# A change to a kernel

A Trainium2 kernel in Tile. Each change is traced through the code before it is run; then its result is given, and at the end why.

## The inputs

From the reference program:

~~~python
D_MODEL = 1024
BATCH = 1
SEQ = 256
DEPTH = 1
GRID_W = 64
CTX_LEN = 256
NA_HEADS = 8
NA_HEAD_DIM = 64
NA_WIDTH = NA_HEADS * NA_HEAD_DIM
WIN_H = 8
WIN_W = 16
NA_KEY_COLS = 2 * WIN_W
ML_HEADS = 4
ML_QK_DIM = 64
ML_V_DIM = 128
ML_QK_WIDTH = ML_HEADS * ML_QK_DIM
ML_WIDTH = ML_HEADS * ML_V_DIM
ML_CHUNK = 64
GATE_SOFTCAP = 15.0
ROPE_BASE = 10000.0
N_EXPERTS = 32
TOP_K = 4
D_EXPERT = D_MODEL
SWIGLU_ALPHA = 1.702
SWIGLU_LIMIT = 7.0
EXPERT_BLOCK = 128
NORM_EPS = 1e-6
NEG_INF = -1e30
CTX_SPLITS = (NA_WIDTH, NA_WIDTH, ML_QK_WIDTH, ML_WIDTH, 4 * ML_HEADS)
LAT_SPLITS = (NA_WIDTH, ML_QK_WIDTH, ML_WIDTH, D_MODEL, D_MODEL)
IN_SPLITS = CTX_SPLITS + LAT_SPLITS
N_CTX_COLS = 2 * NA_WIDTH + ML_QK_WIDTH + ML_WIDTH + 4 * ML_HEADS
N_IN_COLS = N_CTX_COLS + NA_WIDTH + ML_QK_WIDTH + ML_WIDTH + 2 * D_MODEL
DEPTH_2 = 2
CONV_DIM = 512
CONV_WIDTH = 3
RET_HEADS = 4
RET_HEAD_DIM = 128
RET_DIM = RET_HEADS * RET_HEAD_DIM
GLA_HEADS = 4
GLA_KEY_HEAD_DIM = 64
def setup_inputs(seed=0):
    out = dict(first_inputs(seed))
    for name, value in second_inputs(seed + 1).items():
        if name != "x":
            out[name + "_2"] = value
    return out
def setup_inputs(seed=0):
    import zlib
    import numpy as np
    out = dict(_drawn_inputs(seed))
    spreads = {}
    factors = {'g_ffn_post': 3.817, 'b_gate': 8.0, 'b_lin': 8.0, 'b_down': 8.0, 'gla_b_a_2': 3.249}
    for name, (base, spread) in spreads.items():
        noise = np.random.default_rng([zlib.crc32(name.encode()), seed]).standard_normal(out[name].shape)
        drawn = base * np.exp(spread * noise) if base else spread * noise
        out[name] = __import__('jax').numpy.asarray(drawn.astype(out[name].dtype))
    for name, factor in factors.items():
        out[name] = (out[name] * factor).astype(out[name].dtype)
    return out
~~~

## The kernel

This version passes the check below. Parts that the changes do not touch are left out, as marked.

~~~python
from contextlib import ExitStack
import numpy as np
import concourse.bass as bass
import concourse.tile as tile
from concourse import mybir
F32 = mybir.dt.float32
F32R = mybir.dt.float32r
BF16 = mybir.dt.bfloat16
I32 = mybir.dt.int32
U8 = mybir.dt.uint8
AF = mybir.ActivationFunctionType
ALU = mybir.AluOpType
AX = mybir.AxisListType
PSUM = bass.MemoryType.PSUM
P = 128
T = 256
D = 1024
# ... lines 18 to 20 left out
class Weights:
    def __init__(self, k, ahead):
        self.k, self.ahead = k, ahead
        self.items = []
        self.out = {}
        self.loaded = 0
        self.released = 0
        self.tiles = {}
        self.halves = []
        self.nsplit = 0
# ... lines 31 to 36 stand in the diff
        self.items.append((ap, split, pool or "raw"))
        if split:
            kk = ap.shape[1]
            for h in range(2):
                self.halves.append((i, h * kk // 2, kk // 2))
    def load(self):
        k = self.k
        while self.loaded < len(self.items) and not self.paused:
# ... lines 45 to 48 left out
            a, b = ap.shape[1], int(np.prod(ap.shape[2:]))
# ... lines 50 to 68 left out
    def borrow(self):
# ... lines 70 to 74 left out
        self.lent.append(t)
# ... lines 76 to 79 left out
    def split(self, upto, after=()):
        k, nc = self.k, self.k.nc
        n_new = 0
        while self.nsplit <= min(upto, len(self.halves) - 1):
            i, k0, kk = self.halves[self.nsplit]
            if i != self.released:
                break
            raw = self.take()
            n = raw.shape[2]
            hi = k.hl.tile([P, kk, n], F32R, tag="hi", name="hi")
            lo = k.hl.tile([P, kk, n], F32R, tag="lo", name="lo")
            with ExitStack() as order:
                for ins in after[min(len(after) - 1, n_new)] if after else ():
                    order.enter_context(k.tc.issue_after(ins))
                nc.scalar.activation(hi, raw[:, k0:k0 + kk, :], AF.Copy)
                nc.vector.tensor_tensor(lo, raw[:, k0:k0 + kk, :], hi.bitcast(F32), op=ALU.subtract)
            self.made[self.nsplit] = (hi, lo, kk, n)
            if k0 > 0:
                self.release()
            self.nsplit += 1
            n_new += 1
    def half(self):
        self.split(self.nused + self.ahead)
        r = self.made.pop(self.nused)
# ... lines 104 to 110 stand in the diff
class Kit:
    def __init__(self, ctx, tc, d, raw_bufs=4, ahead=2):
        self.ctx, self.tc, self.nc, self.d = ctx, tc, tc.nc, d
        self.const = ctx.enter_context(tc.tile_pool(name="const", bufs=1))
        self.psa = ctx.enter_context(tc.tile_pool(name="psa", bufs=2, space=PSUM))
        self.psb = ctx.enter_context(tc.tile_pool(name="psb", bufs=4, space=PSUM))
        self.pools = {"raw": (ctx.enter_context(tc.tile_pool(name="raw", bufs=raw_bufs)), raw_bufs)}
        self.small = ctx.enter_context(tc.tile_pool(name="small", bufs=4))
        self.hl = None
        self.w = Weights(self, ahead)
# ... lines 121 to 124 left out
    def pb(self, name="pb"):
        return self.psb.tile([P, 512], F32, tag="b", name=name)
    def mm(self, out, l, r, start, stop, skip=False):
        return self.nc.tensor.matmul(out, l, r, start=start, stop=stop, skip_group_check=skip)
# ... lines 129 to 142 left out
    def tok_half(self, ps, xh, xl, k0, half, tbs=(0, 1), first=False, last=False):
        hi, lo, kk, n = half
        for j in range(kk):
            for tb in tbs:
                s = slice(tb * P, tb * P + P)
# ... lines 148 to 151 left out
                for o, out in enumerate(outs):
                    c = slice(o * w, o * w + w)
                    self.mm(out, h, hi[:, j, c], f, False)
                    self.mm(out, h, lo[:, j, c], False, False)
                for o, out in enumerate(outs):
                    c = slice(o * w, o * w + w)
                    self.mm(out, l, hi[:, j, c], False, e)
    def feat_half(self, ps, xh, xl, k0, half, first=False, last=False):
        hi, lo, kk, n = half
        for j in range(kk):
            h, l = xh[:, k0 + j, :], xl[:, k0 + j, :]
            for c in range(n // P):
                s = slice(c * P, c * P + P)
                f, e = first and j == 0 and c == 0, last and j == kk - 1
                self.mm(ps[:, c, :], hi[:, j, s], h, f, False, skip=True)
                self.mm(ps[:, c, :], hi[:, j, s], l, False, False, skip=True)
                self.mm(ps[:, c, :], lo[:, j, s], h, False, e, skip=True)
    def tok_unit(self, xh, xl, nh=4):
        ps = self.pa("t")
# ... lines 171 to 179 left out
    def feat_unit(self, xh, xl, bank):
        ps = bank.rearrange("p (c t) -> p c t", c=2)
# ... lines 182 to 189 left out
    def rstd(self, ssq, n, cols=1):
        nc = self.nc
        ms = self.small.tile([P, cols], F32, tag="ms", name="ms")
        nc.vector.tensor_scalar(ms, ssq, 1.0 / n, EPS, op0=ALU.mult, op1=ALU.add)
        r = self.small.tile([P, cols], F32, tag="rs", name="rs")
        nc.gpsimd.tensor_tensor(r, ms, self.mhalf.to_broadcast([P, cols]), op=ALU.pow)
        return r
    def junk(self):
        return self.sc2.tile([P, 512], F32, tag="junk", name="junk", bufs=1)
# ... lines 199 to 207 left out
    def rms_rows(self, xs, junk):
        ssq = self.small.tile([P, 1], F32, tag="ssq", name="ssq")
        self.nc.scalar.activation(junk, xs, AF.Square, accum_out=ssq)
        return self.rstd(ssq, D)
    def split_to(self, hi, lo, src):
        a = self.nc.scalar.activation(hi, src, AF.Copy)
        b = self.nc.vector.tensor_tensor(lo, src, hi.bitcast(F32), op=ALU.subtract)
        return [a.ins, b.ins]
    def transpose4(self, name, src):
        pt = self.pb(name)
# ... lines 218 to 220 left out
def tables():
    f = np.float32
    i = np.arange(P)
    ident = np.eye(P, dtype=f)
    t = np.arange(T)
    tri = (t[None, :] >= i[:, None]).astype(f)
    dk = 128
    log_g = np.log(1.0 - 2.0 ** (-5.0 - np.arange(4)))
    diff = t[None, :] - i[:, None]
    decay = np.where(diff[None] >= 0, np.exp(log_g[:, None, None] * np.maximum(diff, 0)[None]), 0.0) * dk ** -0.5
    decay = np.ascontiguousarray(decay.transpose(1, 0, 2)).astype(f)
    half = 64
    freq = np.power(f(10000.0), -np.arange(half, dtype=f) / f(half)).astype(f)
# ... lines 234 to 240 stand in the diff
    ang = np.stack([(tok // 64).astype(f)[:, None] * inv, (tok % 64).astype(f)[:, None] * inv], 1)
    cos1 = np.repeat(np.cos(ang)[:, :, None, :], 2, 2)
    sin1 = np.stack([-np.sin(ang), np.sin(ang)], 2)
    rope = np.concatenate([cos1.reshape(2, P, 64), sin1.reshape(2, P, 64)], 0).astype(f)
    qc = 63 - i % 64
    kc = np.arange(64)
    cs = np.clip(qc - 8, 0, 48)
    window = np.where((kc[None] >= cs[:, None]) & (kc[None] < cs[:, None] + 16), 0.0, -1e30).astype(f)
    le = i[:, None] <= i[None, :]
    causal = np.where(np.stack([le, le.T], 1), 0.0, -1e30).astype(f)
# ... lines 251 to 257 stand in the diff
    it = c.tile([P, P + 2], F32, name="ident")
    nc.sync.dma_start(it, d["c_ident"])
    k.ident, k.sel = it[:, 0:P], it[:, P:P + 2]
    k.mhalf = c.tile([P, 1], F32, name="mhalf")
    nc.vector.memset(k.mhalf, -0.5)
    nc.scalar.activation(c.tile([P, 1], F32, name="warm"), k.mhalf, AF.Sigmoid)
def load_rest(k):
    nc, d, c = k.nc, k.d, k.const
    k.tri = c.tile([P, T], F32, name="tri")
    nc.sync.dma_start(k.tri, d["c_tri"])
    e = k.m1.tile([P, 576], F32, name="early")
    nc.sync.dma_start(e, d["c_early"])
    k.cos1 = e[:, 0:128].rearrange("p (b n) -> p b n", b=2)
    k.sin1 = e[:, 128:256].rearrange("p (b f a i) -> p b f a i", b=2, f=2, a=2)
    k.window = e[:, 256:320]
# ... lines 273 to 293 stand in the diff
NEG = -1e30
def weights1(d):
    ada = d["w_ada"][0]
    w_in = d["w_in"][0]
    def cond(i):
        if i < 4:
# ... lines 300 to 321 left out
def block1(k, x, ctx_in, free, ready):
    nc, d, m1, m1e = k.nc, k.d, k.m1, k.m1e
    st = {}
    bg = lambda g: (k.bg.append(g), g)[1]
    v = m1.tile([P, 100], F32, name="v1cols")
    off = {}
    def vectors(names, r0):
# ... lines 329 to 336 left out
        def finish():
            pt = k.pb("vT")
# ... lines 339 to 342 left out
    nc.sync.dma_start(ctx_in, d["ctx"][0].rearrange("(b p) d -> p b d", p=P))
# ... lines 344 to 346 left out
    nc.sync.dma_start(k.bgt, d["b_mlstm_gates"].rearrange("o k h -> o (k h)").to_broadcast([P, 16]))
# ... lines 348 to 355 left out
    for name, src in (("x", x), ("c", ctx_in)):
        xT = m1e.tile([P, 8, T], F32, tag="na_k" if name == "x" else "na_v", name="xnT")
        for tb in range(2):
            junk = k.scr.tile([P, D], F32, tag="s4", name="junk")
            rs = k.rms_rows(src[:, tb, :], junk)
            xn = k.scr.tile([P, D], F32, tag="s4", name="xn")
# ... lines 362 to 373 left out
    def cond(i):
        pm = k.pb("ada")
        for u in range(2):
            w = k.w.take()
            for j in range(4):
                k.mm(pm[32 * j:32 * j + 32, :], sc[:, 4 * u + j, :], w[:, j, :], u == 0, u == 1)
# ... lines 380 to 383 left out
        pt = k.pb("mT")
        for c in range(4):
            k.mm(pt[:, n * c:n * c + n], ms[:, c * P:c * P + P], k.sel[:, 0:n], True, True)
        if i < 4:
            b = b_ada[:, 0:16].rearrange("p (w c) -> p w c", w=2)[:, :, 2 * i:2 * i + 2].unsqueeze(3).to_broadcast([P, 2, 2, 2])
# ... lines 389 to 394 left out
    def modulate(q):
        sA = k.small.tile([P, 2, 2], F32, tag="sA", name="sA")
        g = col("g_mix_pre")[:, 2 * q:2 * q + 2].unsqueeze(2).to_broadcast([P, 2, 2])
        nc.vector.scalar_tensor_tensor(sA, mod[:, 1, 2 * q:2 * q + 2, :], 1.0, g, op0=ALU.add, op1=ALU.mult)
        for name, (hi, lo), w in (("x", hx, 0), ("c", hc, 1)):
# ... lines 400 to 407 left out
            s = (slice(None), slice(2 * q, 2 * q + 2))
# ... lines 409 to 431 left out
        ps = k.pa("u")
# ... lines 433 to 446 left out
        for tb in range(2):
# ... lines 448 to 537 left out
    ps = unit2(512)
# ... lines 539 to 546 left out
    ps = unit2(256)
# ... lines 548 to 551 left out
    def mlstm():
# ... lines 553 to 602 left out
        for tb in range(2):
            sq = k.sc2.tile([P, 4, P], F32, tag="s2", name="sq")
# ... lines 605 to 614 left out
        for tb in range(2):
# ... lines 616 to 628 left out
        ps = k.feat_unit(hx[0], hx[1], pt[:, i, :])
# ... lines 630 to 632 left out
    for i in range(2):
        pt = k.pa("ak")
        k.mid = lambda: cond(7 + i)
        for j in range(2):
            half = k.w.half()
            k.middle(j == 0)
            for b, (hi, lo) in enumerate((hx, hc)):
# ... lines 640 to 651 left out
    def na_bias(c):
        bt = m1e.tile([P, 2, 6, 64], F32, tag="bias", name="bias", bufs=2)
        src = d["rpb"]
        for par in range(2):
            for h in range(2):
                base = (2 * c + h) * 465 + (4 + par) * 31 + 15 - 63
                ap = bass.AP(src.tensor, src.offset + base, [[1, 64], [31, 6], [1, 64]])
                nc.sync.dma_start(bt[64 * par:64 * par + 64, h], ap)
        b2 = bt.rearrange("p h r c -> p (h r) c")
        nc.gpsimd.tensor_tensor(b2, b2, k.window.unsqueeze(1).to_broadcast([P, 12, 64]), op=ALU.add)
        return bt
    def attention():
        bt = na_bias(0)
        for c in range(4):
            pT = [m1e.tile([P, 4, T], F32, tag="w4", name="pT", bufs=2) for _ in range(2)]
            nb = None
            for qt in range(2):
                t = slice(qt * P, qt * P + P)
                ps = [k.pb("as"), k.pb("as")]
                for par in range(2):
                    q = slice(64 * par, 64 * par + 64)
                    k.mm(ps[par], aq[q, c, t], ak[q, c, :], True, True)
                pr = []
                for par in range(2):
                    loc = ps[par][:, 0:T].rearrange("p (r c) -> p r c", r=4)
                    nc.vector.tensor_tensor(loc, loc, bt[:, par, 2 - 2 * qt:6 - 2 * qt, :], op=ALU.add)
                    mx = k.small.tile([P, 1], F32, tag="mx", name="mx")
                    nc.vector.tensor_reduce(mx, ps[par], axis=AX.X, op=ALU.max, negate=True)
                    p = m1e.tile([P, 512], F32, tag="r2", name="p", bufs=4)
                    den = k.small.tile([P, 1], F32, tag="pd", name="pd")
                    nc.scalar.activation(p, ps[par], AF.Exp, bias=mx, accum_out=den)
                    nc.vector.reciprocal(den, den)
                    nc.vector.tensor_scalar(p, p, den, None, op0=ALU.mult)
                    pr.append(p)
                yield
                for par in range(2):
                    pt = k.transpose4("pT", pr[par])
                    if par:
                        nc.vector.tensor_copy(pT[par][:, :, t][:, :, ::-1], pt)
                    else:
                        nc.scalar.copy(pT[par][:, :, t][:, :, ::-1], pt)
# ... lines 693 to 695 left out
            po = k.pb("ao")
            for b in range(4):
                for par in range(2):
                    k.mm(po[64 * par:64 * par + 64, 0:T], av[:, b, (2 * c + par) * 64:(2 * c + par) * 64 + 64], pT[par][:, b, :], b == 0, b == 3)
# ... lines 700 to 703 left out
    merged = m1.tile([P, 2, D], F32, tag="v1", name="merged")
    om = st["om"]
    for h in range(2):
        k.mid = lambda: cond(10 + h)
        ps = unit2(512)
        sg = m1.tile([P, 2, 512], F32, tag="so", name="sg")
        nc.scalar.activation(sg, ps, AF.Sigmoid)
        ps = k.tok_unit(om[0], om[1], 2)
        nc.vector.tensor_tensor(merged[:, :, h * 512:h * 512 + 512], sg, ps, op=ALU.mult)
    sgs = []
    for h in range(2):
        ps = unit2(512)
        sg = m1.tile([P, 2, 512], F32, tag="hm" if h else "ml_kT", name="sga")
        nc.scalar.activation(sg, ps, AF.Sigmoid)
        sgs.append(sg)
# ... lines 719 to 723 left out
    def m_T(h):
        for tb in range(2):
            pt = k.transpose4("mTp", merged[:, tb, 512 * h:512 * h + 512])
            s = (slice(None), slice(4 * h, 4 * h + 4), slice(tb * P, tb * P + P))
            k.split_to(mT[0][s], mT[1][s], pt)
            yield
    def gain(n, c0, dst, dg):
        gv = k.small.tile([P, 8], F32, tag="gv", name="gv")
        nc.vector.tensor_tensor(gv, mod2[:, c0:c0 + 8], col(n), op=ALU.mult)
        nc.vector.tensor_tensor(dg, k.ident.unsqueeze(1).to_broadcast([P, 8, P]), gv.unsqueeze(2).to_broadcast([P, 8, P]), op=ALU.mult)
        def product():
            for h in range(2):
                ps = k.pb("gain")
                k.mm(ps, k.tri[:, P:T], dg[:, 4 * h:4 * h + 4, :].rearrange("p a b -> p (a b)"), True, True)
# ... lines 738 to 740 left out
    gain("g_mix_post", 0, gm, k.scr.tile([P, 8, P], F32, tag="s4", name="dg"))()
    one = k.small.tile([P, 1], F32, tag="one", name="one")
    nc.scalar.activation(one, gm[:, 0:1], AF.Exp, scale=0.0)
    for h in range(2):
        ps = k.tok_unit(oT[0], oT[1], 2)
        nc.vector.tensor_tensor(sgs[h], sgs[h], ps, op=ALU.mult)
        mh = merged[:, :, h * 512:h * 512 + 512]
# ... lines 748 to 750 left out
    gain_f = gain("g_ffn_post", 24, k.gf, m1.tile([P, 8, P], F32, tag="ml_kT", name="dgf"))
# ... lines 752 to 763 left out
    for tb in range(2):
# ... lines 765 to 767 left out
        if tb:
            ins = ready(0)
            with k.tc.issue_after(ins):
                gain_f()
        norms(k, accs[tb], gm, x[:, tb, :])
    ready(1)
def norms(k, ps, gain, xs, tb=0, g=None, pair=None):
    nc = k.nc
# ... lines 776 to 784 stand in the diff
        nc.vector.scalar_tensor_tensor(xs[:, c], u[:, c], rs, xs[:, c], op0=ALU.mult, op1=ALU.add)
        if pair:
            sq = nc.scalar.activation(k.junk(), xs[:, c], AF.Square, accum_out=s[:, h:h + 1])
    if not pair:
        return
    rs = k.rstd2(s)
    xg = []
    for c in cols:
        t = k.sc2.tile([P, 512], F32, tag="s2", name="xg")
        ins = nc.vector.scalar_tensor_tensor(t, xs[:, c], rs, g[:, c], op0=ALU.mult, op1=ALU.mult)
        xg.append(t)
    chain = [ins.ins, sq.ins]
    def transposes():
        for h in range(2):
            q = (slice(None), slice(4 * h, 4 * h + 4), slice(tb * P, tb * P + P))
# ... lines 800 to 802 left out
NE = 32
CAP = 64
def weights_moe(d):
    def blocks(w):
        return [w[2 * i * P:2 * i * P + 2 * P, :].rearrange("(k p) n -> p k n", p=P) for i in range(4)]
    wg, wl, wd = d["w_gate"][0], d["w_lin"][0], d["w_down"][0]
    out = []
    for e in range(NE):
        out += blocks(wg[e]) + blocks(wl[e])
        if e:
            out += blocks(wd[e - 1])
    return out + blocks(wd[NE - 1])
# ... lines 815 to 821 left out
def setup_moe(k, mc):
# ... lines 823 to 826 left out
    nc.sync.dma_start(br, d["b_router"][0:1, :].to_broadcast([P, NE]))
# ... lines 828 to 830 left out
    nc.vector.tensor_tensor(k.wr, wr, k.fA.unsqueeze(2).to_broadcast([P, 8, NE]), op=ALU.mult)
    pl = k.pb("cB")
    for c in range(8):
        k.mm(pl[:, 0:NE], k.fB[:, c:c + 1].to_broadcast([P, P]), wr[:, c, :], c == 0, c == 7)
# ... lines 835 to 837 left out
    nc.vector.tensor_copy(k.bsel, k.bself)
    out = []
    for n in ("b_gate", "b_lin"):
        b = k.scr.tile([96, D], F32, tag="s4", name="b3")
# ... lines 842 to 851 left out
        out.append(b3)
    k.bg_, k.bl_ = out
class Router:
# ... lines 855 to 863 left out
        self.sums = {}
    def transposed(self, tb, xs, xT):
        k, nc = self.k, self.k.nc
        s = k.small.tile([P, 2], F32, tag="ssq2", name="ssq2")
        for q in range(2):
            h = slice(512 * q, 512 * q + 512)
            pt = k.transpose4("hT", xs[:, h])
            nc.vector.tensor_copy(xT[:, 4 * q:4 * q + 4, :], pt)
            nc.scalar.activation(k.junk(), xs[:, h], AF.Square, accum_out=s[:, q:q + 1])
        pl = k.pb("lg")
        for c in range(8):
            ins = k.mm(pl[:, 0:NE], xT[:, c, :], k.wr[:, c, :], c == 0, c == 7)
        self.sums[tb] = s, pl
        return ins.ins
# ... lines 878 to 890 left out
        for tb in range(2):
# ... lines 892 to 900 left out
    def places(self):
        k, nc = self.k, self.k.nc
        mask = self.mask
        pr = k.pb("rk")
        ones = k.tri[:, P:T]
        k.mm(pr[:, 0:32], k.tri[:, 0:P], mask[:, 0, :], True, True)
        k.mm(pr[:, 32:64], ones, mask[:, 0, :], True, False)
        k.mm(pr[:, 32:64], k.tri[:, 0:P], mask[:, 1, :], False, True)
        nc.vector.tensor_tensor(self.rank, mask, pr[:, 0:64].rearrange("p (b e) -> p b e", b=2), op=ALU.mult)
    def counts(self):
        k, nc = self.k, self.k.nc
        pr = k.pb("cnt")
        ones = k.tri[:, P:T]
        for tb in range(2):
            k.mm(pr[:, 0:32], ones, self.mask[:, tb, :], tb == 0, tb == 1)
# ... lines 916 to 929 left out
def moe(k, me, x, ro, sg, sb, between, pauses):
# ... lines 931 to 934 left out
        for tb in range(2):
# ... lines 936 to 941 left out
    def onehots(g):
        oh = me.tile([P, 2, 4, CAP], F32, tag="oh", name="oh", bufs=2)
        ow = k.scr.tile([P, 2, 4, 2, CAP], F32, tag="s4", name="ow")
        xg = me.tile([P, 8, 4 * CAP], F32, tag="xg", name="xg", bufs=2)
        step = gather(k, xg, x, oh.rearrange("p b e s -> p b (e s)"), sg, sb, 4 * CAP)
        def places(lo, hi):
            sh = [P, 2, hi - lo, CAP]
# ... lines 949 to 969 left out
        ps = k.pb(name)
# ... lines 971 to 990 left out
        ps = product(lambda c: aT[:, c % 4, c // 4, :], "dn", pause=pause)
# ... lines 992 to 995 left out
        for tb in range(2):
# ... lines 997 to 1003 left out
    def ahead(q):
# ... lines 1005 to 1096 left out
        for tb in range(2):
# ... lines 1098 to 1105 left out
        for tb in range(2):
# ... lines 1107 to 1131 left out
        ps = product("w_down", lambda c: aT[:, c % 4, c // 4, :])
        nc.scalar.activation(tb_, ps, AF.Copy)
        for tb in range(2):
# ... lines 1135 to 1140 left out
for _n, _s in (("cu", 512), ("cb", 512), ("cc", 512), ("rq", 512), ("rk", 512), ("rv", 512), ("rg", 512),
               ("gq", 256), ("gk", 256), ("gv", 512), ("gr", 512), ("ga", 16),
# ... lines 1143 to 1145 left out
def weights2(d, l):
# ... lines 1147 to 1158 left out
    out += feat_in("gq") + feat_in("gk") + tok_in("gv")
# ... lines 1160 to 1169 left out
    for i in range(nf):
        out += [feat(g, i * 256), feat(u, i * 256)]
        if i:
            out.append(down[i - 1])
    out.append(down[nf - 1])
    return out
def setup2(k, me):
# ... lines 1177 to 1181 left out
    for l in range(2):
# ... lines 1183 to 1190 left out
        k.off2.append(off)
    pt = k.pb("rowsT")
# ... lines 1193 to 1195 left out
    tmp = k.scr.tile([P, 4, 2, 64], F32, tag="s4", name="angles")
# ... lines 1197 to 1200 left out
    ang = tmp[:, 0]
    for b in range(2):
        nc.vector.tensor_scalar(ang[:, b, :], k.freq2, pos[:, b:b + 1], None, op0=ALU.mult)
    k.cos2 = c.tile([P, 2, 64], F32, name="cos2")
    k.sin2 = c.tile([P, 2, 2, 64], F32, name="sin2")
    two_pi = 2.0 * np.pi
    c1 = 6.28125
    c2 = float((np.float32(two_pi - c1).view(np.uint32) & np.uint32(0xFFFFF000)).view(np.float32))
    c3 = float(np.float32(two_pi - c1 - c2))
    lim = float(np.float32(3.1415925))
    for shift, out in ((0.0, k.sin2[:, :, 1, :]), (0.25, k.cos2)):
        n_i = k.sc2.tile([P, 2, 64], I32, tag="s2", name="n_i")
        nc.vector.tensor_scalar(n_i, ang, 1.0 / two_pi, shift, op0=ALU.mult, op1=ALU.add)
        n_f = tmp[:, 1]
        nc.vector.tensor_copy(n_f, n_i)
        rr = tmp[:, 2]
# ... lines 1217 to 1219 left out
        if shift:
            nc.vector.tensor_scalar(rr, rr, np.pi / 2, None, op0=ALU.add)
# ... lines 1222 to 1226 left out
def layer2(k, l, x, hT, last):
    nc, d, mx = k.nc, k.d, k.mx
    off, cols = k.off2[l], k.cols2
    (hh, hl), chain, tr = hT
    st = {}
    wga = mx.tile([P, 8, 32], F32, tag="wga", name="wga")
    nc.gpsimd.memset(wga, 0.0)
    wa2 = mx.tile([P, 256], F32, tag="wa2", name="wa2")
# ... lines 1235 to 1238 left out
    ba = mx.tile([P, 256], F32, tag="ba", name="ba")
    nc.sync.dma_start(ba, d["gla_b_a_2"][l:l + 1, :].to_broadcast([P, 256]))
    npost = mx.tile([P, D], F32, tag="npost", name="npost")
    nc.sync.dma_start(npost, d["norm_mix_post_2"][l:l + 1, :].to_broadcast([P, D]))
    gpre = mx.tile([P, D], F32, tag="gpre", name="gpre")
    nc.sync.dma_start(gpre, d["norm_ffn_pre_2"][l:l + 1, :].to_broadcast([P, D]))
    def rotate(ps, name):
        for tb in range(2):
            qs = mx.tile([P, 4, 2, 64], F32, tag="q2d", name="qs", bufs=2)
            nc.scalar.activation(qs, ps[:, tb, :].rearrange("p (h a f) -> p h a f", h=4, a=2), AF.Copy)
            ro = mx.tile([P, 4, 2, 64], F32, tag="q2e", name="ro", bufs=2)
            for a in range(2):
                nc.gpsimd.tensor_tensor(ro[:, :, a, :], qs[:, :, 1 - a, :],
                                        k.sin2[:, tb, a, :].unsqueeze(1).to_broadcast([P, 4, 64]), op=ALU.mult)
            q8 = qs.rearrange("p h a f -> p (h a) f")
            nc.vector.tensor_tensor(q8, q8, k.cos2[:, tb, :].unsqueeze(1).to_broadcast([P, 8, 64]), op=ALU.mult)
            nc.vector.tensor_tensor(qs, qs, ro, op=ALU.add)
            st[name, tb] = qs
    def heads_T(name, dst, tag):
        t = mx.tile([P, 4, T], F32, tag=tag, name=dst)
        yield
        for tb in range(2):
# ... lines 1261 to 1264 left out
    def copy_tok(ps, tag):
        t = mx.tile([P, 2, 512], F32, tag=tag, name=tag)
        nc.scalar.activation(t, ps, AF.Copy)
        return t
    def pv(S, v, name):
        py = [k.pb(name), k.pb(name)]
        for h in range(4):
            o = slice(h * P, h * P + P)
            s00, s01, s11 = S(h)
            k.mm(py[0][:, o], s00, v[:, 0, o], True, True)
            k.mm(py[1][:, o], s01, v[:, 0, o], True, False)
            k.mm(py[1][:, o], s11, v[:, 1, o], False, True)
        return py
# ... lines 1278 to 1288 stand in the diff
            if h % 2:
                yield
        py = pv(lambda h: (S[h][:, 0:P], S[h][:, P:T], S[h][:, T:T + P]), rv, "ry")
        for tb in range(2):
            y = mx.tile([P, 512], F32, tag="y", name="yr", bufs=2)
            p4 = py[tb].rearrange("p (h v) -> p h v", h=4)
# ... lines 1295 to 1298 left out
            nc.vector.tensor_tensor(y.rearrange("p (h v) -> p h v", h=4), p4, m2.unsqueeze(2).to_broadcast([P, 4, P]), op=ALU.subtract)
            st["yb", tb] = y
        yield
    def gla_gate():
        pg = k.pb("ga")
        n = 0
        for i in range(2):
            for src in (hh, hl):
                for j in range(4):
# ... lines 1308 to 1326 stand in the diff
        pg = k.pb("GT")
        for c in range(2):
            o = 256 * c
            k.mm(pg[:, o:o + 256], la[:, 0, c * P:c * P + P], k.tri, True, False)
            k.mm(pg[:, o + P:o + 256], la[:, 1, c * P:c * P + P], k.tri[:, 0:P], False, True)
        GT = mx.tile([P, 2, T], F32, tag="GT", name="GT")
# ... lines 1333 to 1335 left out
    def gla_chain():
        gq, gk, gv, GT = st["gq"], st["gk"], st["gv"], st["GT"]
        S = mx.tile([P, 2, 4, P], F32, tag="q4a", name="gS")
        So = mx.tile([P, 2, 2, P], F32, tag="q2o", name="gSo")
        def z_level(n):
# ... lines 1341 to 1344 left out
            df = mx.tile([P, 2, T], F32, tag="q2d", name="df", bufs=2)
            d4 = v(df)
            nc.gpsimd.tensor_tensor(d4, g4, g4[:, :, m - 1:m].to_broadcast([P, 2 * T // n, n]), op=ALU.subtract)
            nc.scalar.activation(d4[:, :, 0:m], d4[:, :, 0:m], AF.Exp, scale=-1.0 / 16.0)
            nc.scalar.activation(d4[:, :, m:n], d4[:, :, m:n], AF.Exp, scale=1.0 / 16.0)
            z = mx.tile([P, 2, T], F32, tag="q2e", name="zl", bufs=2)
            z4 = v(z)
# ... lines 1352 to 1370 stand in the diff
        for i, n in enumerate(LEVELS):
            zn = z_level(LEVELS[i + 1]) if i + 1 < len(LEVELS) else None
            if n == T:
                ps = [k.pb("go"), k.pb("go")]
                for c in range(2):
                    for par in range(2):
                        q = slice(64 * par, 64 * par + 64)
                        k.mm(ps[par][:, c * P:c * P + P], z[q, c, 0:P], z[q, c, P:T], True, True)
# ... lines 1379 to 1388 stand in the diff
            yield
        py = pv(lambda h: (S[:, h % 2, h // 2 * 2, :], So[:, h % 2, h // 2, :], S[:, h % 2, h // 2 * 2 + 1, :]), gv, "gy")
        for tb in range(2):
            y = mx.tile([P, 512], F32, tag="y", name="yg", bufs=2)
            nc.scalar.activation(y, py[tb], AF.Copy)
            st["yc", tb] = y
        yield
    def finish(name, sz, gcol, pair):
        yh, yl = pair
        for tb in range(2):
            y = st[name, tb]
            y4 = y.rearrange("p (h v) -> p h v", h=4)
            sq = k.sc2.tile([P, 4, P], F32, tag="s2", name="sq")
            nc.scalar.activation(sq, y4, AF.Square)
            s2 = k.small.tile([P, 4], F32, tag="hs", name="hs")
            nc.vector.tensor_reduce(s2, sq, axis=AX.X, op=ALU.add)
            rs = k.rstd(s2, P, 4)
            nc.vector.tensor_tensor(y4, y4, rs.unsqueeze(2).to_broadcast([P, 4, P]), op=ALU.mult)
# ... lines 1407 to 1409 left out
        for tb in range(2):
            pt = k.transpose4("yT", st.pop((name, tb)))
            yT = k.sc2.tile([P, 4, P], F32, tag="s2", name="yT")
            nc.vector.tensor_tensor(yT, pt, gcol.unsqueeze(2).to_broadcast([P, 4, P]), op=ALU.mult)
            s = (slice(None), slice(None), slice(tb * P, tb * P + P))
# ... lines 1415 to 1417 left out
    def y_pair():
        return (mx.tile([P, 4, T], F32R, tag="yh", name="yh"), mx.tile([P, 4, T], F32R, tag="yl", name="yl"))
    def bg(g):
        k.bg.append(g)
        return g
    hv = k.w.hold(4, chain)
    ps = k.pa("t")
    for tb in range(2):
        if tb:
            tr()
        for i in range(4):
            k.tok_half({tb: [ps[:, tb, :]]}, hh, hl, 2 * i, hv[i], tbs=(tb,), first=i == 0, last=i == 3)
    rotate(ps, "rq")
    g = bg(heads_T("rq", "qT", "q4a"))
    ps = k.tok_unit(hh, hl)
# ... lines 1433 to 1435 left out
    ps = k.tok_unit(hh, hl)
# ... lines 1437 to 1439 left out
    zc = mx.tile([P, 4, T + 2], F32, tag="sg", name="zc")
    nc.gpsimd.memset(zc[:, :, 0:2], 0.0)
    for step in range(3):
        pt = k.pa("cv")
        if step == 2:
            ya = y_pair()
        for i in range(2):
            ps = k.feat_unit(hh, hl, pt[:, i, :])
            z2 = zc[:, 2 * i:2 * i + 2, 2:]
            if step == 0:
                nc.scalar.activation(z2, ps, AF.Copy)
            elif step == 1:
                nc.vector.tensor_tensor(z2, z2, ps, op=ALU.mult)
            else:
# ... lines 1454 to 1460 stand in the diff
                    nc.vector.tensor_tensor(cv, cv, ps[:, c, :], op=ALU.mult)
                    k.split_to(ya[0][:, j, :], ya[1][:, j, :], cv)
    k.drain(g_ret)
    g = bg(gla_gate())
    gqk = mx.tile([P, 2, 2, T], F32, tag="q4b", name="gqk")
    pt = k.pa("gqk")
    nc.scalar.activation(gqk[:, 0], k.feat_unit(hh, hl, pt[:, 0, :]), AF.Copy, scale=0.125)
    nc.scalar.activation(gqk[:, 1], k.feat_unit(hh, hl, pt[:, 1, :]), AF.Copy)
    st["gq"], st["gk"] = gqk[:, 0], gqk[:, 1]
    ps = k.tok_unit(hh, hl)
# ... lines 1471 to 1473 left out
    merged = mx.tile([P, 2, D], F32, tag="merged", name="merged")
    def gated(pair, first=False, wait=None, between=None):
        yh, yl = pair
        for h in range(2):
            ps = k.tok_unit(hh, hl)
            sg = mx.tile([P, 2, 512], F32, tag="sg", name="sg")
# ... lines 1480 to 1483 left out
            m = merged[:, :, h * 512:h * 512 + 512]
# ... lines 1485 to 1491 left out
    def silu_unit():
        ps = k.tok_unit(hh, hl)
        sz = mx.tile([P, 2, 512], F32, tag="sz", name="sz")
        nc.scalar.activation(sz, ps, AF.Sigmoid)
        nc.vector.tensor_tensor(sz, sz, ps, op=ALU.mult)
# ... lines 1497 to 1501 left out
    g = bg(finish("yb", sz, cols[:, o:o + 4], yb))
    gated(yb, wait=g)
# ... lines 1504 to 1507 left out
    g = bg(finish("yc", sz, cols[:, o:o + 4], yc))
    mT = x_pair(k, "mT")
    def m_T(h):
        for tb in range(2):
            pt = k.transpose4("mTp", merged[:, tb, 512 * h:512 * h + 512])
            s = (slice(None), slice(4 * h, 4 * h + 4), slice(tb * P, tb * P + P))
            k.split_to(mT[0][s], mT[1][s], pt)
            yield
    gated(yc, wait=g, between=lambda: bg(m_T(0)))
# ... lines 1517 to 1527 left out
    for tb in range(2):
# ... lines 1529 to 1532 left out
        if tb == 0:
            chain = tr()
    fpost = mx.tile([P, D], F32, tag="npost", name="fpost")
    nc.sync.dma_start(fpost, d["norm_ffn_post_2"][l:l + 1, :].to_broadcast([P, D]))
    if last is None:
        nc.sync.dma_start(gpre, d["norm_mix_pre_2"][l + 1:l + 2, :].to_broadcast([P, D]))
    nf = d["w_ffn_gate_2"].shape[2] // 256
# ... lines 1540 to 1546 stand in the diff
        nc.vector.tensor_tensor(fs, fs, pg, op=ALU.mult)
        nc.vector.tensor_tensor(fs, fs, pu, op=ALU.mult)
        return fs
    prev = a_pair()
    hv = k.w.hold(4, chain)
    fss = []
    for tb in range(2):
        if tb:
            tr()
        ps = k.pb("fgu")
# ... lines 1557 to 1559 left out
        fss.append(swiglu([P, 256], ps[:, 0:256], ps[:, 256:512]))
    def first_T(pair):
        for tb in range(2):
            yield
            pt = k.pb("fT")
            for j in range(2):
                nc.tensor.transpose(pt[:, j * P:j * P + P], fss[tb][:, j * P:j * P + P], k.ident)
            q = (slice(None), slice(None), slice(tb * P, tb * P + P))
# ... lines 1568 to 1573 left out
    for i in range(1, nf):
        pg = k.feat_unit(xp[0], xp[1], k.pb("fg"))
        pu = k.feat_unit(xp[0], xp[1], k.pb("fu"))
# ... lines 1577 to 1585 left out
    for tb in range(2):
        for j, pr in enumerate((prev, pair)):
# ... lines 1588 to 1596 left out
def program(tc, d, out):
    nc = tc.nc
    with ExitStack() as ctx:
        k = Kit(ctx, tc, d, raw_bufs=RAW["raw"], ahead=1)
        for ap, split in weights1(d):
            k.w.add(ap, split=split)
        turn = [n for n in RAW for _ in range(RAW[n])]
        for i, ap in enumerate(weights_moe(d)):
            k.w.add(ap, split=False, pool=turn[i % len(turn)])
# ... lines 1606 to 1612 left out
        k.scr = ctx.enter_context(tc.tile_pool(name="scr", bufs=2))
        k.sc2 = ctx.enter_context(tc.tile_pool(name="sc2", bufs=3))
        load_early(k)
        for tb in range(2):
            nc.sync.dma_start(x[:, tb, :], d["x"][0, tb * P:tb * P + P, :])
        def pool(stack, name, bufs=1, **kw):
            return stack.enter_context(tc.tile_pool(name=name, bufs=bufs, **kw))
        mo, mo2 = ExitStack(), ExitStack()
        with ExitStack() as c1:
            k.xt = pool(c1, "xt1", 2)
            k.hl = pool(c1, "hl1", 3)
# ... lines 1624 to 1628 left out
            def free():
                early.close()
                k.c2 = pool(ctx, "c2", side="right", reuse_waits="tile")
                k.mc = pool(mo, "mc", side="right", reuse_waits="tile")
                k.pools["raw2"] = (pool(mo, "raw2", RAW["raw2"], side="right", reuse_waits="tile"), RAW["raw2"])
# ... lines 1634 to 1646 left out
        me = pool(mo2, "me", reuse_waits="tile")
        k.pools["raw3"] = (pool(mo2, "raw3", RAW["raw3"], reuse_waits="tile"), RAW["raw3"])
        k.w.load()
        def setup(acc):
            ro.counts()
            load3(k, k.scr)
# ... lines 1653 to 1661 stand in the diff
            if tb == 0:
                chain = tr()
        mo.close()
        k.mx = pool(ctx, "mx", reuse_waits="tile")
        def last(tb):
            nc.sync.dma_start(out[0, tb * P:tb * P + P, :], x[:, tb, :])
# ... lines 1668 to 1670 left out
_INS = ['x', 'c', 'ctx', 'c_ctx', 'w_ada', 'b_ada', 'g_mix_pre', 'g_mix_post', 'g_ffn_pre', 'g_ffn_post', 'w_in',
# ... lines 1672 to 1676 left out
def kernel(**inputs):
# ... lines 1678 to 1681 left out
    given = {n: np.ascontiguousarray(inputs[n]) for n in _INS}
    given.update(tables())
    for n, a in given.items():
        arrays[f"in_{n}_dram"] = a
        views[n] = nc.dram_tensor(f"in_{n}_dram", a.shape, mybir.dt.from_np(a.dtype), kind="ExternalInput").ap()
# ... lines 1687 to 1691 left out
~~~

## The check

Each version is built for the chip and then run in the instruction-level simulator with its race detector on. The run must end, and the outputs must be finite and agree with the reference within bounds. A version can fail by a data race, a semaphore race, a deadlock, NaN or inf, wrong values, a read of memory that it has not written, or a refusal by the build. The simulator fills memory that was never written with NaN and refuses most reads of bytes that still belong to an earlier tile. Tile gives a tile its slot at its first write; tiles of one tag take their slots in the order in which the code first writes them, while other ready work may be reordered; a deadlock over slots is found when the kernel is built. The race detector takes semaphore waits and drains, with what follows from them, as order. Queue order serves between TensorE's matmuls and transposes, except in the row-tile case below; on another engine it does not order a compute instruction's write after an earlier compute instruction's read, whatever the distance. It also counts as data races, when nothing orders them, two engines on one PSUM bank and 32-partition quadrant, reads included; two matmuls from different row tiles of one tiling mode into one bank and quadrant; and two Pool instructions in which different Q7 cores both read or both write the same 16 partitions, the cores being counted from each operand's start partition. A wait on an engine's compute instruction covers its earlier compute instructions. Most reads of SBUF or PSUM bytes last written under another tensor's name are refused, padding included.

## Change 1, to the kernel above

~~~diff
--- before.py
+++ after.py
@@ -31,6 +31,7 @@
         self.nused = 0
         self.made = {}
         self.paused = False
+        self.spare = 0
         self.lent = []
     def add(self, ap, split=True, pool=None):
         i = len(self.items)
@@ -104,7 +105,7 @@
         self.nused += 1
         return r
     def hold(self, n, after=()):
-        self.split(self.nused + n - 1, after)
+        self.split(self.nused + n - 1 + self.spare, after)
         r = [self.made.pop(self.nused + i) for i in range(n)]
         self.nused += n
         return r
@@ -234,7 +235,7 @@
     lm = []
     for n in (128, 64, 32, 16, 8, 4, 2):
         same = (i[:, None] // n) == (i[None, :] // n)
-        lm.append(same & (i[:, None] % n < n // 2) & (i[None, :] % n >= n // 2))
+        lm.append((same & (i[:, None] % n < n // 2))[:, i % n >= n // 2])
     lmask = np.stack(lm, 1).astype(f)
     inv = np.power(f(10000.0), -np.arange(16, dtype=f) / f(16)).astype(f)
     tok = np.arange(T)
@@ -251,7 +252,7 @@
     sel = (i[:, None] % 32 == np.arange(2)[None]).astype(f)
     early = np.concatenate([rope.transpose(1, 0, 2).reshape(P, 256), window, causal.reshape(P, 256)], 1)
     return dict(c_early=early, c_ident=np.concatenate([ident, sel], 1), c_tri=tri, c_decay=decay.reshape(P, 4 * T), c_freq2=np.tile(freq, (P, 1)),
-                c_lmask=lmask.reshape(P, 7 * P), c_iota=np.tile(np.arange(65, dtype=f), (P, 1)),
+                c_lmask=lmask.reshape(P, 7 * 64), c_iota=np.tile(np.arange(65, dtype=f), (P, 1)),
                 c_bsel=np.tile(np.eye(32, dtype=f), (3, 1)))
 def load_early(k):
     nc, d, c = k.nc, k.d, k.const
@@ -273,21 +274,21 @@
     k.causal = e[:, 320:576].rearrange("p (w t) -> p w t", w=2)
 def load_late(k, c, tmp):
     nc, d = k.nc, k.d
-    k.iota = c.tile([P, 65], F32, name="iota")
+    k.iota = tmp.tile([P, 65], F32, name="iota")
     nc.sync.dma_start(k.iota, d["c_iota"])
     k.iota1 = k.iota[:, 1:65]
-    k.bself = c.tile([96, 32], F32, name="bself")
+    k.bself = tmp.tile([96, 32], F32, name="bself")
     nc.sync.dma_start(k.bself, d["c_bsel"])
-    k.freq2 = c.tile([P, 64], F32, name="freq2")
+    k.freq2 = tmp.tile([P, 64], F32, name="freq2")
     nc.sync.dma_start(k.freq2, d["c_freq2"])
     k.decay = c.tile([P, 4, T], F32, name="decay")
     nc.sync.dma_start(k.decay, d["c_decay"].rearrange("p (h t) -> p h t", h=4))
-    k.lmask = c.tile([P, 7, P], U8, name="lmask")
+    k.lmask = c.tile([P, 7, 64], U8, name="lmask")
 def load3(k, tmp):
     nc, d = k.nc, k.d
     k.gpre = k.mc.tile([P, D], F32, tag="bd", name="gpre")
     nc.gpsimd.dma_start(k.gpre, d["norm_mix_pre_2"][0:1, :].to_broadcast([P, D]))
-    lm = tmp.tile([P, 7, P], F32, tag="s4", name="lm")
+    lm = tmp.tile([P, 7, 64], F32, tag="s4", name="lm")
     nc.gpsimd.dma_start(lm, d["c_lmask"].rearrange("p (l t) -> p l t", l=7))
     nc.vector.tensor_copy(k.lmask, lm)
 C1 = dict(na_k=0, na_v=512, ml_k=1024, ml_v=1280, ml_g=1792, na_q=1808, ml_q=2320, ml_o=2576, gate_na=3088, gate_ml=4112)
@@ -776,9 +777,12 @@
     cols = [slice(512 * h, 512 * h + 512) for h in range(2)]
     s = k.small.tile([P, 2], F32, tag="ssq2", name="ssq2")
     u = k.scr.tile([P, D], F32, tag="s4", name="u")
-    for h, c in enumerate(cols):
-        nc.scalar.activation(k.junk(), ps[:, h, :], AF.Square, accum_out=s[:, h:h + 1])
-        nc.vector.tensor_tensor(u[:, c], ps[:, h, :], gain[:, c], op=ALU.mult)
+    sq, us = [], []
+    for h in range(2):
+        sq.append(nc.scalar.activation(k.junk(), ps[:, h, :], AF.Square, accum_out=s[:, h:h + 1]).ins)
+        c = cols[1 - h]
+        us.append(nc.vector.tensor_tensor(u[:, c], ps[:, 1 - h, :], gain[:, c], op=ALU.mult).ins)
+        k.tc.declare_no_dep(us[h], sq[h], reason="other bank")
     rs = k.rstd2(s)
     s = k.small.tile([P, 2], F32, tag="ssq2", name="ssq2")
     for h, c in enumerate(cols):
@@ -1278,11 +1282,12 @@
     def ret_chain():
         qT, kT, rv = st["qT"], st["kT"], st["rv"]
         S = []
+        sds = mx.tile([P, 4, 384], F32, tag="merged", name="sds")
         for h in range(4):
             ps = k.pb("rS")
             k.mm(ps[:, 0:256], kT[:, h, 0:P], qT[:, h, :], True, True)
             k.mm(ps[:, 256:384], kT[:, h, P:T], qT[:, h, P:T], True, True)
-            sd = mx.tile([P, 384], F32, tag="q2f", name="sd", bufs=4)
+            sd = sds[:, h, :]
             nc.vector.tensor_tensor(sd[:, 0:256], ps[:, 0:256], k.decay[:, h, :], op=ALU.mult)
             nc.vector.tensor_tensor(sd[:, 256:384], ps[:, 256:384], k.decay[:, h, 0:P], op=ALU.mult)
             S.append(sd)
@@ -1308,19 +1313,19 @@
                     nc.tensor.matmul(pg[32 * j:32 * j + 32, 0:T], wga[:, 4 * i + j, :], src[:, 4 * i + j, :].bitcast(F32),
                                      start=n == 0, stop=n == 3)
                 n += 1
-        gaT = mx.tile([P, T], F32, tag="gaT", name="gaT")
+        gaT = mx.tile([P, T], F32, tag="q2o", name="gaT")
         nc.scalar.activation(gaT, pg[:, 0:T], AF.Copy)
         yield
         pl = k.pb("gl")
         for tb in range(2):
             k.mm(pl[:, tb * 256:tb * 256 + 256], gaT[:, tb * P:tb * P + P], wa2, True, True)
-        z = mx.tile([P, 2, 256], F32, tag="q2f", name="z", bufs=4)
+        z = mx.tile([P, 2, 256], F32, tag="q2f", name="z", bufs=3)
         nc.vector.tensor_tensor(z, pl.rearrange("p (b n) -> p b n", b=2), ba.unsqueeze(1).to_broadcast([P, 2, 256]), op=ALU.add)
-        e = mx.tile([P, 2, 256], F32, tag="q2f", name="e", bufs=4)
+        e = mx.tile([P, 2, 256], F32, tag="q2f", name="e", bufs=3)
         nc.vector.scalar_tensor_tensor(e, z, -1.0, z, op0=ALU.mult, op1=ALU.min)
         nc.scalar.activation(e, e, AF.Exp)
         nc.scalar.activation(e, e, AF.Ln, bias=1.0)
-        la = mx.tile([P, 2, 256], F32, tag="q2f", name="la", bufs=4)
+        la = mx.tile([P, 2, 256], F32, tag="q2f", name="la", bufs=3)
         nc.vector.scalar_tensor_tensor(la, z, 0.0, e, op0=ALU.min, op1=ALU.subtract)
         yield
         yield
@@ -1352,19 +1357,29 @@
             nc.vector.tensor_tensor(z4[:, :, 0:m], d4[:, :, 0:m], v(gk)[:, :, 0:m], op=ALU.mult)
             nc.vector.tensor_tensor(z4[:, :, m:n], d4[:, :, m:n], v(gq)[:, :, m:n], op=ALU.mult)
             return z
-        def blocks(a, b):
+        def blocks(z, n):
+            m = n // 2
             ps = [k.pb("gs"), k.pb("gs")]
             for c in range(2):
                 for tb in range(2):
                     for par in range(2):
                         q = slice(64 * par, 64 * par + 64)
-                        o = (2 * c + tb) * P
-                        s = slice(tb * P, tb * P + P)
-                        k.mm(ps[par][:, o:o + P], a[q, c, s], b[q, c, s], True, True)
+                        o = (2 * c + tb) * 64
+                        zs = z[q, c, tb * P:tb * P + P]
+                        k.mm(ps[par][:, o:o + 64].rearrange("p (b j) -> p b j", j=m), zs,
+                             zs.rearrange("p (b n) -> p b n", n=n)[:, :, m:n], True, True)
             return ps
-        ps = blocks(gk, gq)
+        qk = mx.tile([P, 2, T], F32, tag="q2d", name="qk", bufs=2)
+        nc.gpsimd.tensor_tensor(qk, gq, gk, op=ALU.mult)
+        pd = [k.pb("gd"), k.pb("gd")]
+        for c in range(2):
+            for tb in range(2):
+                for par in range(2):
+                    q = slice(64 * par, 64 * par + 64)
+                    o = 2 * c + tb
+                    k.mm(pd[par][:, o:o + 1], qk[q, c, tb * P:tb * P + P], k.tri[q, P:P + 1], True, True)
         for par in range(2):
-            nc.vector.tensor_tensor(S[:, par], ps[par].rearrange("p (a t) -> p a t", a=4),
+            nc.vector.tensor_tensor(S[:, par], pd[par][:, 0:4].unsqueeze(2).to_broadcast([P, 4, P]),
                                     k.ident.unsqueeze(1).to_broadcast([P, 4, P]), op=ALU.mult)
         z = z_level(LEVELS[0])
         yield
@@ -1379,10 +1394,13 @@
                 for par in range(2):
                     nc.scalar.activation(So[:, par], ps[par][:, 0:256].rearrange("p (c t) -> p c t", c=2), AF.Copy)
             else:
-                ps = blocks(z, z)
-                m = k.lmask[:, i - 1, :].unsqueeze(1).to_broadcast([P, 4, P])
+                ps = blocks(z, n)
+                m = n // 2
+                lm = k.lmask[:, i - 1, :].unsqueeze(1).to_broadcast([P, 4, 64])
                 for par in range(2):
-                    nc.vector.copy_predicated(S[:, par], m, ps[par].rearrange("p (a t) -> p a t", a=4))
+                    Sr = S[:, par].rearrange("p a (b n) -> p a b n", n=n)[:, :, :, m:n]
+                    sh = lambda ap: ap.rearrange("p a (b j) -> p a b j", j=m)
+                    nc.vector.copy_predicated(Sr, sh(lm), sh(ps[par][:, 0:256].rearrange("p (a t) -> p a t", a=4)))
             z = zn
             yield
         while "yb_done" not in st:
@@ -1454,7 +1472,7 @@
                 for c in range(2):
                     j = 2 * i + c
                     w = [cols[:, off["conv"] + 4 * t + j:off["conv"] + 4 * t + j + 1] for t in range(3)]
-                    cv = mx.tile([P, T], F32, tag="cv", name="cv", bufs=2)
+                    cv = mx.tile([P, T], F32, tag="q2d", name="cv", bufs=2)
                     nc.vector.tensor_scalar(cv, zc[:, j, 0:T], w[0], None, op0=ALU.mult)
                     nc.vector.scalar_tensor_tensor(cv, zc[:, j, 1:T + 1], w[1], cv, op0=ALU.mult, op1=ALU.add)
                     nc.vector.scalar_tensor_tensor(cv, zc[:, j, 2:T + 2], w[2], cv, op0=ALU.mult, op1=ALU.add)
@@ -1540,7 +1558,7 @@
     accs = [k.pa("f0"), k.pa("f1")]
     outs = {tb: [accs[tb][:, 0, :], accs[tb][:, 1, :]] for tb in range(2)}
     def a_pair():
-        return (mx.tile([P, 2, T], F32R, tag="q2e", name="ah", bufs=2), mx.tile([P, 2, T], F32R, tag="q2f", name="al", bufs=4))
+        return (mx.tile([P, 2, T], F32R, tag="q2e", name="ah", bufs=2), mx.tile([P, 2, T], F32R, tag="q2f", name="al", bufs=3))
     def swiglu(n, pg, pu):
         fs = mx.tile(n, F32, tag="q2d", name="fs", bufs=2)
         nc.scalar.activation(fs, pg, AF.Sigmoid)
@@ -1653,9 +1671,9 @@
             setup2(k, me)
         acc = moe(k, me, x, ro, k.fA, k.fB, {1: setup, 3: lambda acc: overflow(k, me, x, ro, k.fA, k.fB, acc)}, (3,))
         mo2.close()
-        k.w.ahead = 2
+        k.w.ahead, k.w.spare = 3, 1
         k.xt = pool(ctx, "xt2", 2, reuse_waits="tile")
-        k.hl = pool(ctx, "hl2", 4, reuse_waits="tile")
+        k.hl = pool(ctx, "hl2", 5, reuse_waits="tile")
         hT = x_pair(k, "h")
         for tb in range(2):
             tr = norms(k, acc[tb], k.gf, x[:, tb, :], tb, k.gpre, hT)
~~~

### Trace

1. Hunks in order.
- `Weights`: new field `spare`; `hold` splits `spare` more halves from pool `hl` (tags hi, lo).
- `tables`, `load_late`, `load3`: `lmask` keeps only columns with `i % n >= n // 2`, so [P,7,128] becomes [P,7,64]; `iota`, `bself`, `freq2` move from pool `c` to `tmp`.
- `norms`: ScalarE squares `ps[:, h, :]` while VectorE reads `ps[:, 1 - h, :]`; `declare_no_dep(us[h], sq[h])` per trip.
- `ret_chain`: four `sd` become slices of one tile `sds`, tag "merged".
- `gla_gate`, `a_pair`: `gaT` to tag "q2o"; tag "q2f" goes from 4 to 3 slots.
- `blocks`: 64 output columns per block; the diagonal comes from `qk` (tag "q2d") and two PSUM tiles `pd`; `copy_predicated` on half-block views.
- conv: `cv` to tag "q2d".
- `program`: `ahead` 3, `spare` 1, `hl2` 5 slots.

2. `norms`, banks. `ps` is a `pa` tile, used elsewhere as `ps[:, tb, :]` with 512 fp32 columns, so `ps[:,0,:]` and `ps[:,1,:]` are 2 KiB each, banks B0 and B1. Trip 0: sq0 (ScalarE) reads B0, us0 (VectorE) reads B1. Trip 1: sq1 reads B1, us1 reads B0. The dropped edges are (us0, sq0) and (us1, sq1), each on different banks. The same-bank pairs are (sq0, us1) on B0 and (us0, sq1) on B1. The Trainium skill, "PSUM — Partial Sum Buffer", states that two engines on one bank and quadrant collide even when both read. Were those pairs ordered only through a dropped edge? No: Tile serialises any same-bank pair of two engines within a tensor, and neither pair is named in a declaration, so sq1 waits on us0 and us1 on sq0. `u` gets columns 512:1024, then 0:512, each with its own `gain[:, c]`; `s` gets both columns before `rstd2`. Values are unchanged.

3. Mask table. For each n in (128 … 2), `i % n >= n // 2` keeps 64 of 128 columns; 7·64 = 448 matches both tiles. Compact column b·m + j is full column b·n + m + j. Row condition: same block and `i % n < n // 2`, as before.

4. `blocks(z, n)`. `o` = 0, 64, 128, 192; the output ends at column 256. n=128: m=64, rhs [64,1,64]. n=16: m=8, rhs [64,8,8]. n=2: m=1, rhs [64,64,1] with step 2. The output is 128 partitions by 64 contiguous columns in the order (b, j), the order of the mask. par 0 (rows 0–63) and par 1 (rows 64–127) are different row tiles and write `ps[0]` and `ps[1]`, separate banks. `copy_predicated` reads `ps[par][:, 0:256]`, all written, as a=4 by t=64 split into (b, j); `Sr` is [P,4,b,m] on the upper halves. `Sr` has three free dims with steps 128, n, 1, `lm` a zero step on a; both SBUF operands start at partition 0, one input is in PSUM. The operands fit a 4-D pattern.

5. Diagonal. The old code kept the diagonal of gk^T·gq, that is the sum over 64 partitions of gk·gq. `qk = gq * gk` on GpSimd has SBUF operands only, all from partition 0. `k.tri[q, P:P + 1]` is column 128, and 128 >= i holds on every row, so it is all ones. Each matmul writes column o = 0..3 of `pd[par]` with start and stop true; the Trainium skill's PSUM page says a first matmul clears bits, not data, so earlier columns survive. The two row tiles again have separate banks. `S[:, par]` reads columns 0:4 only, broadcast against `ident`, index a = 2c + tb as before. A one-column fp32 matmul is one output column within a bank, 4-byte aligned. Same sums over the same 64 partitions, with the products now formed on GpSimd.

6. Tag "q2d", 2 slots. Write order: qs(rq,0), qs(rq,1), qs(rk,0), qs(rk,1), four `cv`, `qk`, each `df`, `fs`. Does `cv` wait on a `qs` whose reader comes later? The `qs` readers are in `heads_T`; `ret_chain` begins by reading `st["kT"]`, and conv step 2 comes after two full steps of `feat_unit`. The lines 1433–1439 that drain `heads_T` are left out. Each `cv` is released by its own `split_to`. `qk` is released by the `pd` matmuls, which need only `qk`, `tri` and `psb` slots; the old code took two `psb` tiles at the same point. `df` of level 0 takes the other slot. No cycle shows in the printed lines.

7. Tag "merged", 1 slot. `sds` is 4·384·4 = 6144 B, within the 8192 B of `merged`. `sds` is written and last read (`pv`) inside `ret_chain`, drained by `k.drain(g_ret)` before `merged = mx.tile(...)`. In the next layer `sds` follows the earlier `merged`, whose last readers are the `m_T` transposes ahead of the FFN. Every byte `pv` reads, 0:384 per head, is written under `sds`.

8. Tag "q2o", 1 slot. `gaT` is written, then read by the two `pl` matmuls. `So` is first written in `gla_chain`, which needs `st["GT"]` from the end of `gla_gate`. `So` is last read in `pv` of the same layer, before the next `gaT`. The order is linear.

9. Tag "q2f", 3 slots. `z`, `e`, `la` are live together at `la = min(z,0) - e`: three slots for three tiles, with `sd` gone from the tag. Earlier holders are the `al` tiles of the previous FFN, paired with `ah`, which has only 2 slots, so at most two pairs are live. That count fits.

10. Weights. `hold(4)` splits up to index nused+4: five halves live, `hl2` has 5 slots per tag. The slot of the first new half is freed by matmuls traced before `hold`. The next `half()` splits up to (old nused+4)+3, three more, into slots of hv0–hv2, whose readers `tok_half` for both tb are already traced. In steady state four halves are live. `after[min(len(after) - 1, n_new)]` is clamped. The held matmuls for tb=1 need `tr()`, whose `split_to` runs on the same engines, traced before these later splits.

11. Moved constants and space. The call of `load_late` and the pool passed as `tmp` are left out. The readers sit in `setup_moe`, `onehots`, `setup2` and `overflow`, all before `mo2.close()` and `mo.close()`. Each tile is written by its DMA under its own name. Growth: one more hi and lo slot, for [P,2,512] fp32r 2·4096 = 8192 B. Savings: `cv` 2048, one "q2f" slot 2048, `gaT` 1024, `lmask` 448, and up to 260+128+256 for the constants: 6212 B. Net about 2 KiB; the full total cannot be formed.

12. Weighing. No fault follows from the printed lines. The riskiest access is the crossed PSUM read in `norms`, closed by `ps[:, 1 - h, :]`, which puts each declared pair on different banks and leaves the same-bank pairs tracked. Next come SBUF space and `cv` on "q2d", both resting partly on omitted lines. The version is expected to pass.

Verdict before the run: it passes the check (chance of passing: 66 in 100).

### Result

The version passed the check.

## Why change 1 passed

A near version failed with a data race:

~~~text
PsumBankConflict: PSUM bank conflict (core 0): PE WRITE(gd_7969) and the earlier PE WRITE(gd_7969) both use PSUM bank 7, partitions 0-31, and nothing orders them: the earlier instruction is PE instruction #4451 and engine PE is only synchronized with PE instructions through #4389. PSUM collision: two Tensor Engine matmuls from different row tiles (stationary operands at SBUF partitions 0 and 64, tiling mode 64x128) write the same PSUM bank quadrant (partitions 0-127 and 0-127) without ordering. The PE array runs different row tiles of one tiling mode concurrently; on trn2 this is NRT error 1004 (PSUM_COLLISION) at 4 or more fp32 columns per matmul and silently wrong sums at 1-2 columns.
[cut]
~~~

From that version to this one:

~~~diff
--- before.py
+++ after.py
@@ -1372,13 +1372,13 @@
         qk = mx.tile([P, 2, T], F32, tag="q2d", name="qk", bufs=2)
         nc.gpsimd.tensor_tensor(qk, gq, gk, op=ALU.mult)
-        pd = k.pb("gd")
+        pd = [k.pb("gd"), k.pb("gd")]
         for c in range(2):
             for tb in range(2):
                 for par in range(2):
                     q = slice(64 * par, 64 * par + 64)
-                    o = 4 * par + 2 * c + tb
-                    k.mm(pd[:, o:o + 1], qk[q, c, tb * P:tb * P + P], k.tri[q, P:P + 1], True, True)
+                    o = 2 * c + tb
+                    k.mm(pd[par][:, o:o + 1], qk[q, c, tb * P:tb * P + P], k.tri[q, P:P + 1], True, True)
         for par in range(2):
-            nc.vector.tensor_tensor(S[:, par], pd[:, 4 * par:4 * par + 4].unsqueeze(2).to_broadcast([P, 4, P]),
+            nc.vector.tensor_tensor(S[:, par], pd[par][:, 0:4].unsqueeze(2).to_broadcast([P, 4, P]),
                                     k.ident.unsqueeze(1).to_broadcast([P, 4, P]), op=ALU.mult)
         z = z_level(LEVELS[0])
~~~

The most fragile new access is the diagonal product in `gla_chain`. Its innermost loop alternates `q = slice(64 * par, 64 * par + 64)`, so consecutive matmuls take `qk` from SBUF partitions 0 and 64. These are two row tiles, and both write output partitions 0-127.

The deciding rule is in the message and in the Trainium skill, "PSUM — Partial Sum Buffer". Two TensorE writes from different row tiles of one tiling mode collide in one bank and quadrant. The result is error 1004 at 4 or more fp32 columns, and silently wrong sums at 1-2. The two sources agree.

The near version had one tile, `pd = k.pb("gd")`, with `o = 4 * par + 2 * c + tb`. Columns 0-3 and 4-7 are disjoint but share a bank. The message shows both writes on `gd_7969`, bank 7, likely a `par` 0 matmul and the `par` 1 matmul after it. Each writes one column, so on a chip the sums would likely be wrong without an error (not run).

`pd = [k.pb("gd"), k.pb("gd")]` gives each row tile its own [P, 512] fp32 tile, a whole 2 KiB bank, and `pd[par][:, o:o + 1]` keeps each row tile there. `blocks` is protected the same way by `ps = [k.pb("gs"), k.pb("gs")]`.

The trace in hindsight. Step 5 decided it: "The two row tiles again have separate banks" closes the place where the near version failed. Step 12 ranked the crossed read in `norms` as riskiest instead; step 2 had closed it. The counts 448, 6144, 8192 and 6212 hold on recount.

Step 2 rested on the left-out definition of `pa`. Step 6 rested on the left-out drain of `heads_T`. Step 11 rested on the left-out call of `load_late`, the unprinted readers of `iota` and an unformed space total. The pass settles these for the build and simulator: space fits, "q2d" has no slot cycle, and the moved constants are read under their own names. Chip behaviour is not run.

To carry over. When a change adds matmuls of one tiling mode whose stationary operands start at different SBUF partitions (here 0 and 64) and whose outputs cover the same PSUM partitions, check that each row tile writes its own PSUM bank, or that a wait or a drain orders them. Disjoint columns of one bank do not separate them, even at one column per matmul.
